# Hybrid transformer step: two feed-forwards, gated recurrence, latent attention, paged decode

A Trainium2 kernel in Tile, and a series of changes to it. Each change is traced through the code, then its result is given.

The kernel keeps 544 token columns as two halves of 256 and 288 and runs a feed-forward layer, a mixing layer with recurrent and attention heads, and a second feed-forward layer. Weights stream in through `wraw`, are split into high and low float32r parts, and are multiplied by `mm3` as three matmuls per pair into PSUM tiles of the tag `acc`. Large activations live in one-buffer tags of the pool `act`, such as `uha`, `hb` and `q0`, and each tag is used by several tiles in turn. A tile takes its slot at its first write, and that write waits until every accessor of the previous holder is done. Python generators such as `project`, `value`, `ffn` and `decode` are advanced with `next` so that independent work is interleaved in the code.

## The inputs

The reference program's inputs, by name, type and shape:

~~~text
x_prompt: float32 [1, 512, 1024]
x_sample: float32 [8, 4, 1024]
cache_kv_latent: float32 [1, 320, 128, 256]
cache_k_rope: float32 [1, 320, 128, 64]
state_hgrn: float32 [1, 8, 4, 128, 128]
page_table: int32 [8, 32]
hgrn_lb_logits: float32 [2, 512]
norm_g: float32 [1, 6, 1024]
w_ffn_gate: float32 [1, 2, 1024, 2816]
w_ffn_up: float32 [1, 2, 1024, 2816]
w_ffn_down: float32 [1, 2, 2816, 1024]
w_in: float32 [1, 1024, 3136]
q_norm_g: float32 [1, 768]
w_q_up: float32 [1, 768, 4, 192]
kv_norm_g: float32 [1, 256]
w_kv_up: float32 [1, 256, 4, 256]
hg_norm_g: float32 [1, 128]
w_out: float32 [1, 1024, 1024]
~~~

## The kernel

This version passes the check below. Parts that the changes do not touch are left out, as marked.

~~~python
import numpy as np
from contextlib import ExitStack, contextmanager
import concourse.bass as bass
import concourse.tile as tile
from concourse import mybir
from concourse._compat import with_exitstack
F32 = mybir.dt.float32
F32R = mybir.dt.float32r
BF16 = mybir.dt.bfloat16
I32 = mybir.dt.int32
U8 = mybir.dt.uint8
AF = mybir.ActivationFunctionType
ALU = mybir.AluOpType
AX = mybir.AxisListType
P = 128
D = 1024
KD = D // P
TP = 512
NB = 8
NT = 4
TS = NB * NT
T = TP + TS
HS = (256, T - 256)
HM = max(HS)
DFF = 2816
NF = DFF // P
FCH = (((0, 8), (8, 7), (15, 7)), ((0, 6), (6, 6), (12, 5), (17, 5)))
NH = 4
R = 256
RD = 64
QL = 768
KQ = QL // P
PAST = 4096
PAGE = 128
NPG = PAST // PAGE
ROWS = 8
NBLK = PAST * NB // (P * ROWS)
EPS = 1e-6
SCALE = 1.0 / float(np.sqrt(192.0))
NEG = -1e30
STAG = 4
PJ, PJU = ((0, 0, 0, 0), (2, 2, 2, 9)), 0
NPS, PRT = {"ps": 4, "acc": 4, "pr": 1}, "ps"
USQ, PPOOL = (), 2
JOBS = (0, 1, 2, 6, 7, 8, 3, 4, 5)
CQ, NST = (0, 0, 0, 0, 3), 3
FILL = (3, (6,), 8)
PTB, PEB, QNB = 2, 2, 1
QB, DRATE = 1, 0.8
KHB, STB = 2, 1
NAT_D, NAT_N = 8, 8
POOL_D, POOL_M, POOL_N, POOL_E, POOL_F = 4, 4, 4, 0, 4
LEVELS = (64, 32, 16, 8, 4, 2, 1)
C_ID, C_COS, C_SIN, C_RST, C_CAUS, C_NEW, C_VB, C_P8 = np.cumsum([0, 128, T, T, T, 128, TS, NB]).tolist()
C_W = C_P8 + 1
V_QG, V_KVG, V_HGG, V_LB = 48, 54, 56, 57
V_N = 65
def _constants():
# ... lines 59 to 61 left out
    pos = np.concatenate([np.arange(TP), PAST + np.tile(np.arange(NT), NB)]).astype(np.float32)
    half = RD // 2
    inv = np.power(np.float32(10000.0), -np.arange(half, dtype=np.float32) / np.float32(half)).astype(np.float32)
    ang = pos[None, :] * inv[p % half][:, None]
# ... lines 66 to 84 left out
def hybrid_step_kernel(
    ctx: ExitStack,
    tc: tile.TileContext,
    x_p, x_s, pool_c, pool_r, state, ptl, vecs, w_g, w_u, w_d, w_in, w_q, w_kv, w_o, cf, cm,
    y_p, y_s, ckv_p, kr_p, st_p, ckv_s, kr_s, st_s,
):
    nc = tc.nc
    sb = ctx.enter_context(tc.tile_pool(name="sb", bufs=1))
    act = ctx.enter_context(tc.tile_pool(name="act", bufs=1))
    pp = ctx.enter_context(tc.tile_pool(name="pp", bufs=1, space=bass.MemoryType.PSUM))
    dr = ctx.enter_context(tc.tile_pool(name="dr", bufs=1, space=bass.MemoryType.DRAM))
    cur = [sb]
    nc.scalar.preload_act_table_set("natural_log_exp_and_others")
    halves = (slice(0, HS[0]), slice(HS[0], T))
    BOTH = (0, 1)
    def mk(shape, dt, tag, bufs=1, pool=None):
        return (pool or cur[-1]).tile(shape, dt, name=tag, tag=tag, bufs=bufs)
    @contextmanager
    def scope(name):
        with tc.tile_pool(name=name, bufs=1, reuse_waits="tile") as p_:
            cur.append(p_)
            yield p_
            cur.pop()
    def ps(name, tag="ps"):
        return pp.tile([P, 512], F32, name=name, tag=tag, bufs=NPS[tag])
    def f32(ap):
        return ap.bitcast(F32)
    def actslot(name, x, dt=F32, shape=None):
        return mk(shape or [P, KD, HS[x]], dt, name + "ab"[x], pool=act)
    ident = mk([P, P], F32, "ident")
    nc.scalar.dma_start(ident, cf[:, C_ID : C_ID + P])
    h = [actslot("h", x) for x in BOTH]
    def hslices(lo, n):
        out = []
        for x in BOTH:
            o = halves[x].start
            a, b = max(lo, o), min(lo + n, halves[x].stop)
            if a < b:
                out.append((x, slice(a - o, b - o), slice(a - lo, b - lo)))
        return out
# ... lines 125 to 151 left out
    with scope("cst"):
# ... lines 153 to 180 left out
        nc.vector.tensor_copy(newb, cb[:, P:])
        mskf = mk([P, len(LEVELS) + 1, P], F32, "mskf")
        nc.scalar.dma_start(mskf, cm)
        nc.gpsimd.tensor_copy(msk, mskf)
    def gcol(j):
        return gv[:, j : j + 1]
    def split(hi, lo, src):
        nc.scalar.copy(hi, src)
        nc.vector.tensor_tensor(lo, src, f32(hi), op=ALU.subtract)
    def tmp(tag, n, bufs=2, pool=sb):
        return mk([P, HM], F32, tag, bufs, pool=pool)[:, :n]
    def sumsq_pe(srcs):
        n = srcs[0].shape[-1]
        pr = ps("pr", PRT)
        for k, s in enumerate(srcs):
            q = tmp("sq1", n)
            nc.scalar.activation(q, s, AF.Square)
            nc.tensor.matmul(pr[:, :n], ones, q, start=k == 0, stop=k == len(srcs) - 1)
        return pr[:, :n]
    def sumsq(srcs, eng=None):
        n = srcs[0].shape[-1]
        acc = tmp("ssq", n)
        for k, s in enumerate(srcs):
            if k == 0:
                nc.scalar.activation(acc, s, AF.Square)
            else:
                q = tmp("sq1", n)
                nc.scalar.activation(q, s, AF.Square)
                (eng or nc.vector).tensor_tensor(acc, acc, q, op=ALU.add)
        return allsum(acc)
    def allsum(acc):
        pr = ps("pr", PRT)
        n = acc.shape[-1]
        nc.tensor.matmul(pr[:, :n], ones, acc, start=True, stop=True)
        return pr[:, :n]
    def rstd(out, ss, n, r=None):
        t = tmp("rs_t", out.shape[-1])
        if r is None:
            nc.scalar.activation(t, ss, AF.Ln, scale=1.0 / n, bias=epst)
            nc.scalar.activation(out, t, AF.Exp, scale=-0.5)
        else:
            nc.vector.tensor_tensor(t, r, r, op=ALU.mult)
            nc.vector.scalar_tensor_tensor(t, ss, 1.0 / n, t, op0=ALU.mult, op1=ALU.mult)
            nc.scalar.activation(t, t, AF.Ln, scale=1.0, bias=epst)
            nc.scalar.activation(t, t, AF.Exp, scale=-0.5)
            nc.vector.tensor_tensor(out, t, r, op=ALU.mult)
    def scaled_split(hi, lo, src, g):
        nc.scalar.mul(hi, src, g)
        nc.vector.scalar_tensor_tensor(lo, src, g, f32(hi), op0=ALU.mult, op1=ALU.subtract)
    def make_u(norm, x):
        h_ = actslot("uh", x, F32R)
        l_ = actslot("ul", x, F32R)
        r = tmp("rn" + "ab"[x], HS[x], 1)
        for k in range(KD):
            scaled_split(h_[:, k], l_[:, k], h[x][:, k], gcol(norm * 8 + k))
        rstd(r, (sumsq_pe if norm in USQ else sumsq)([h[x][:, k] for k in range(KD)]), D)
        return h_, l_, r
    wcnt = [0, 0]
    def weight(srcs, kt, bufs=0):
        w = mk([P, 8, P], F32, "wraw", 3, pool=sb)
        if bufs:
            wh = mk([P, 8, P], F32R, "whx", STAG, pool=st)
            wl = mk([P, 8, P], F32R, "wlx", STAG, pool=st)
        else:
            wh = mk([P, 8, P], F32R, "wh", 2, pool=sb)
            wl = mk([P, 8, P], F32R, "wl", 2, pool=sb)
        n = P // len(srcs)
        for i, s in enumerate(srcs):
            nc.sync.dma_start(w[:, :kt, i * n : (i + 1) * n], s)
        wcnt[0] += 1
        nc.scalar.copy(wh[:, :kt], w[:, :kt])
        eng = nc.gpsimd if wcnt[1] and wcnt[0] % POOL_D < wcnt[1] else nc.vector
        eng.tensor_tensor(wl[:, :kt], w[:, :kt], f32(wh[:, :kt]), op=ALU.subtract)
        return wh, wl, kt
    def mm3(out, pairs):
        n = 0
        last = 3 * len(pairs) - 1
        for (ah, al), (bh, bl) in pairs:
            for a, b in ((ah, bh), (ah, bl), (al, bh)):
                nc.tensor.matmul(out, a, b, start=n == 0, stop=n == last)
                n += 1
    def gemm(wt, act_):
        wh, wl, kt = wt
        acc = ps("acc", "acc")
        n = act_[0].shape[-1]
        mm3(acc[:, :n], [((wh[:, k], wl[:, k]), (act_[0][:, k], act_[1][:, k])) for k in range(kt)])
        return acc[:, :n]
    def wcols(w, k0, kt, c0, n=P):
        return w[k0 * P : (k0 + kt) * P, c0 : c0 + n].rearrange("(k p) f -> p k f", p=P)
    def scale_sq(acc, mT, d, g, norm):
        q = acc if d == 0 else tmp("sq1", acc.shape[-1])
        nc.scalar.activation(q, mT[:, d], AF.Square)
        if d:
            nc.vector.tensor_tensor(acc, acc, q, op=ALU.add)
        nc.scalar.mul(mT[:, d], mT[:, d], g[:, norm * 8 + d : norm * 8 + d + 1])
    def post(x, mT, acc, r):
        s = tmp("s_post", HS[x])
        rstd(s, allsum(acc), D, r)
        yield
        for k in range(0, KD, 2):
            ks = slice(k, k + 2)
            eng = nc.gpsimd if KD - k <= PPOOL else nc.vector
            eng.tensor_tensor(mT[:, ks], mT[:, ks], s[:, None, :].broadcast_to([P, 2, HS[x]]), op=ALU.mult)
            eng.tensor_tensor(h[x][:, ks], h[x][:, ks], mT[:, ks], op=ALU.add)
    def sigmoid(out, z):
        nc.scalar.activation(out, z, AF.Exp, scale=-1.0)
        nc.scalar.activation(out, out, AF.Ln, bias=ones[:, :1])
        nc.scalar.activation(out, out, AF.Exp, scale=-1.0)
    def ffn(i, n_pre, n_post, xs, after=None, pre=None):
        pool = cur[-1]
        yield
        u = pre or {x: make_u(n_pre, x) for x in xs}
        r2 = {}
        for x in xs:
            r2[x] = u[x][2]
        yield
        mT = {x: actslot("m", x) for x in xs}
        ends = []
        for c, (f0, nf) in enumerate(FCH[i]):
            hh = {x: mk([P, FCH[i][0][1], HS[x]], F32R, "hh" + "ab"[x], pool=pool) for x in xs}
            hl = {x: mk([P, FCH[i][0][1], HS[x]], F32R, "hl" + "ab"[x], pool=pool) for x in xs}
            for j in range(nf):
                f = f0 + j
                wg_ = weight([wcols(w_g[i], 0, KD, f * P)], KD)
                ga = {x: gemm(wg_, u[x]) for x in xs}
                wu_ = weight([wcols(w_u[i], 0, KD, f * P)], KD)
                up = {x: gemm(wu_, u[x]) for x in xs}
                for x in xs:
                    s = tmp("sil", HS[x], 3, pool)
                    t = tmp("sit", HS[x], 2, pool)
                    nc.vector.tensor_tensor(s, ga[x], r2[x], op=ALU.mult)
                    sigmoid(t, s)
                    nc.vector.tensor_tensor(s, s, t, op=ALU.mult)
                    nc.vector.tensor_tensor(s, s, up[x], op=ALU.mult)
                    split(hh[x][:, j], hl[x][:, j], s)
                yield
            last = c == len(FCH[i]) - 1
            if last:
                sacc = {x: tmp("ssm" + "ab"[x], HS[x], 1, pool) for x in xs}
            groups = [(d,) for d in range(KD)] if not last or len(xs) == 1 else [(d,) for d in range(KD - STAG)] + [tuple(range(KD - STAG, KD))]
            for grp in groups:
                wts = {d: weight([wcols(w_d[i], f0, nf, d * P)], nf, bufs=len(grp) > 1) for d in grp}
                for x in xs:
                    for d in grp:
                        acc = gemm(wts[d], (hh[x], hl[x]))
                        if c == 0:
                            nc.scalar.copy(mT[x][:, d], acc)
                        else:
                            nc.vector.tensor_tensor(mT[x][:, d], mT[x][:, d], acc, op=ALU.add)
                        if last:
                            scale_sq(sacc[x], mT[x], d, gq, n_post)
                    if last and grp is groups[-1]:
                        ends.append((x, post(x, mT[x], sacc[x], u[x][2])))
                        next(ends[-1][1])
                yield
        for x, p in ends:
            next(p, None)
            if after:
                after(x)
    stg = ExitStack()
    st = stg.enter_context(tc.tile_pool(name="st", bufs=1, side="right", reuse_waits="tile"))
    with scope("ffn0"):
        U = [None, None]
        hsp = [dr.tile([P, KD, HS[x]], F32, name="hsp%d" % x, tag="hsp%d" % x) for x in BOTH]
        def pre_mix(x):
            nc.sync.dma_start(hsp[x], h[x])
            U[x] = make_u(2, x)
# ... lines 348 to 351 left out
    def unspill(x):
        h[x] = mk([P, KD, HS[x]], F32, ("q0", "hb")[x], pool=act)
        nc.sync.dma_start(h[x], hsp[x])
    dK = ctx.enter_context(tc.tile_pool(name="dk", bufs=1))
# ... lines 356 to 358 left out
    q2 = qsT.rearrange("p j b t h -> p j (b t h)")
    def project(x):
        unspill(x)
        oh = actslot("uh", x, F32R)
        ol = actslot("ul", x, F32R)
        for k in range(KD):
            split(oh[:, k], ol[:, k], oT[x][:, k])
        yield
        mT = actslot("m", x)
        sacc = tmp("ssp", HS[x], 1, dK)
        for d in range(KD):
            acc = gemm(weight([wcols(w_o, 0, KD, d * P)], KD), (oh, ol))
            nc.scalar.copy(mT[:, d], acc)
            scale_sq(sacc, mT, d, gv, 3)
            yield
        yield from post(x, mT, sacc, None)
    def store(x):
        for i in range(5):
            n = P if i < 4 else TS
            for x_, src, dst in hslices(i * P, n):
                if x_ != x:
                    continue
                m = src.stop - src.start
                yt = mk([P, D], F32, "yt", 2)
                for q in range(2):
                    py = ps("py")
                    for k in range(4):
                        nc.tensor.transpose(py[:m, k * P : (k + 1) * P], h[x][:, 4 * q + k, src], ident)
                    nc.scalar.copy(yt[:m, q * 512 : (q + 1) * 512], py[:m])
                nc.sync.dma_start(y_p[i * P + dst.start : i * P + dst.stop, :] if i < 4 else y_s, yt[:m])
    with scope("mix") as mx_:
        Kh = mk([P, 3, T], F32R, "ha", pool=act)
        zkv = mk([P, 3, T], F32, "hb", pool=act)
        zc, krz = zkv[:, :2], zkv[:, 2]
        trig = mk([P, NH * HS[1]], F32, "trig")[:, : 2 * T].rearrange("p (i t) -> p i t", i=2)
        nc.scalar.dma_start(trig, cf[:, C_COS : C_COS + 2 * T].rearrange("p (i t) -> p i t", i=2))
        cosT, sinT = trig[:, 0], trig[:, 1]
        Cnh = mk([P, 4, R], F32R, "Cnh")
        Cnl = mk([P, 4, R], F32R, "Cnl")
        q0 = mk([P, 2, KQ, HS[0]], F32R, "q0", pool=act)
        q1 = mk([P, 2, KQ, HS[1]], F32R, "q1")
        qh, ql = (q0[:, 0], q1[:, 0]), (q0[:, 1], q1[:, 1])
        s_q = [mk([P, HS[x]], F32, "s_q%d" % x) for x in BOTH]
        def zgemm(srcs):
            w = weight(srcs, KD)
            return [gemm(w, U[x]) for x in BOTH]
        def cq(j, a, x):
            scaled_split(qh[x][:, j], ql[x][:, j], a, gcol(V_QG + j))
            q = tmp("sq1", HS[x])
            nc.scalar.activation(s_q[x] if j == 0 else q, a, AF.Square)
            if j:
                nc.vector.tensor_tensor(s_q[x], s_q[x], q, op=ALU.add)
        def kvz(j, a, x):
            nc.scalar.copy(zkv[:, j, halves[x]], a)
        def job(i):
            if i < KQ:
                return [wcols(w_in, 0, KD, 2048 + i * P)], cq, i
            i -= KQ
            if i < 2:
                return [wcols(w_in, 0, KD, 2816 + i * P)], kvz, i
            return [wcols(w_in, 0, KD, 3072, RD)] * 2, kvz, i
        jobs = iter(JOBS)
        def more(n):
            for i in [i for _, i in zip(range(n), jobs)]:
                srcs, ev, j = job(i)
                for x, a in enumerate(zgemm(srcs)):
                    ev(j, a, x)
        first = [(weight(srcs, KD, True), ev, j) for srcs, ev, j in (job(next(jobs)) for _ in range(NST))]
        for x in BOTH:
            for w, ev, j in first:
                ev(j, gemm(w, U[x]), x)
        stg.close()
        def rope(dst, src):
            sw = mk([P, T], F32, "rp_sw")
            for a in range(4):
                b = a ^ 1
                nc.scalar.copy(sw[32 * a : 32 * a + 32], src[32 * b : 32 * b + 32])
            nc.vector.tensor_tensor(sw, sw, sinT, op=ALU.mult)
            nc.vector.tensor_tensor(dst, src, cosT, op=ALU.mult)
            nc.vector.tensor_tensor(dst, dst, sw, op=ALU.add)
        def hgrn(hd):
            def zcol(z, off):
                a = zgemm([wcols(w_in, 0, KD, off + hd * P)])
                for x, hs in enumerate(halves):
                    nc.vector.tensor_tensor(z[:, hs], a[x], U[x][2], op=ALU.mult)
            q = mk([P, T], F32, "g_q", 2)
            sg = mk([P, T], F32, "g_sg")
            zcol(q, 0)
            sigmoid(sg, q)
            nc.vector.tensor_tensor(q, q, sg, op=ALU.mult)
            f = mk([P, T], F32, "g_f", 2)
# ... lines 450 to 473 left out
            A = mk([P, 4, P], F32, "g_A")
# ... lines 475 to 477 left out
            for l, m in enumerate(LEVELS + (0,)):
                if m:
                    n = (T if m <= 2 else TP) // (2 * m)
                    E = mk([P, T], F32, "g_E", 2)
                    X = mk([P, T], F32, "g_X", 2)
                    def v4(t):
                        return t[:, : n * 2 * m].rearrange("p (n t m) -> p n t m", t=2, m=m)
# ... lines 485 to 524 left out
            S = None
            for c in range(4):
# ... lines 527 to 537 left out
                S = S2
# ... lines 539 to 567 left out
        with scope("at2"):
# ... lines 569 to 575 left out
            Q = [(qh[x], ql[x]) for x in BOTH]
            with scope("kv"):
# ... lines 578 to 602 left out
                more(9)
                for x in BOTH:
                    rstd(s_q[x], allsum(s_q[x]), QL, U[x][2])
                for g in range(2):
                    w = weight([wq[:, :, 2 * g + i, P:] for i in range(2)], KQ)
                    a = [gemm(w, Q[x]) for x in BOTH]
                    qz = mk([P, T], F32, "qz")
                    for x, hs in enumerate(halves):
                        nc.vector.tensor_tensor(qz[:, hs], a[x], s_q[x], op=ALU.mult)
                    qr = mk([P, T], F32, "qr")
                    rope(qr, qz)
                    split(qrh[:, g], qrl[:, g], qr)
                    for i in range(2):
                        nc.scalar.copy(qsT[0:RD, 2, :, :, 2 * g + i], qr[i * RD : (i + 1) * RD, TP:].rearrange("p (b t) -> p b t", b=NB))
                cna = mk([P, 5, R + RD], F32, "uha", pool=act)
                for i in range(5):
                    n = P if i < 4 else TS
                    po = ps("po")
                    for j, (s, m) in enumerate(((ckT[:, 0], P), (ckT[:, 1], P), (krT[0:RD], RD))):
                        nc.tensor.transpose(po[:n, j * P : j * P + m], s[:, i * P : i * P + n], ident[:m, :m])
                    cn = cna[:, i]
                    nc.scalar.copy(cn[:n], po[:n, : R + RD])
                    if i < 4:
                        split(Cnh[:, i], Cnl[:, i], cn[:, :R])
                    else:
                        nc.vector.tensor_copy(cns, cn[:n, :R])
                    dst = (ckv_p[i * P : (i + 1) * P], kr_p[i * P : (i + 1) * P]) if i < 4 else (ckv_s, kr_s)
                    nc.sync.dma_start(dst[0], cn[:n, :R])
                    nc.sync.dma_start(dst[1], cn[:n, R:])
                for j in range(2):
                    nc.vector.tensor_copy(kss[:, j], ckT[:, j, TP:])
                nc.vector.tensor_copy(kss[0:RD, 2], krT[0:RD, TP:])
            att = ExitStack()
            att.enter_context(scope("at3"))
            qlt = {}
            qnb = mk([P, NH, HS[1]], F32, "trig", pool=mx_)
            def prep(hd):
                w = weight([wq[:, :, hd, :P]], KQ)
                a = [gemm(w, Q[x]) for x in BOTH]
                qn = tmp("qn", HS[0], QNB, cur[-1])
                nc.vector.tensor_tensor(qn, a[0], s_q[0], op=ALU.mult)
                nc.vector.tensor_tensor(qnb[:, hd], a[1], s_q[1], op=ALU.mult)
                absorb(hd, 0, qn)
            def absorb(hd, x, qn):
                n = HS[x]
                qnh = mk([P, HM], F32R, "qnh", QNB)[:, :n]
                qnl = mk([P, HM], F32R, "qnl", QNB)[:, :n]
                split(qnh, qnl, qn)
                if hd % 2 == 0:
                    qlt[x, hd // 2] = actslot(("ul", "uh")[hd // 2], 1, F32R, [P, 2, 2, 2, n])
                qlr = qlt[x, hd // 2][:, hd % 2]
                for j in range(2):
                    a = ps("acc", "acc")
                    js = slice(j * P, (j + 1) * P)
                    mm3(a[:, :n], [((ukh[:, hd, js], ukl[:, hd, js]), (qnh, qnl))])
                    split(qlr[:, 0, j], qlr[:, 1, j], a[:, :n])
                    if x == 1:
                        nc.scalar.copy(qsT[:, j, :, :, hd], a[:, n - TS : n].rearrange("p (b t) -> p b t", b=NB))
            def soft(hd, x):
                qlr = qlt[x, hd // 2][:, hd % 2]
                qlh, qll = qlr[:, 0], qlr[:, 1]
                r0 = (hd % 2) * RD
                q0 = 2 * x
                ss, pes = {}, {}
                for qt in (q0, q0 + 1):
                    qs = slice(qt * P, (qt + 1) * P)
                    ls = slice((qt - q0) * P, (qt - q0 + 1) * P)
                    N = (qt + 1) * P
                    s = ss[qt] = ps("s")
                    n = 0
                    for j in range(3):
                        if j < 2:
                            qq = (qlh[:, j, ls], qll[:, j, ls])
                            kk = (Kh[:, j, :N], Kl[:, j, :N])
                        else:
                            qq = (qrh[r0 : r0 + RD, hd // 2, qs], qrl[r0 : r0 + RD, hd // 2, qs])
                            kk = (Kh[r0 : r0 + RD, 2, :N], Kl[r0 : r0 + RD, 2, :N])
                        for a_, b_ in ((0, 0), (0, 1), (1, 0)):
                            nc.tensor.matmul(s[:, :N], qq[a_], kk[b_], start=n == 0, stop=False, skip_group_check=True)
                            n += 1
                    nc.tensor.matmul(s[:, qt * P : N], idb, causb, start=False, stop=True, skip_group_check=True)
                for qt in (q0, q0 + 1):
                    N = (qt + 1) * P
                    s = ss[qt]
                    mx = mk([P, 1], F32, "mx", 2, pool=sb)
                    nc.vector.tensor_reduce(mx, s[:, :N], axis=AX.X, op=ALU.max)
                    nc.vector.tensor_scalar_mul(mx, mx, -SCALE)
                    pe = pes[qt] = mk([P, TP], F32, "pe", PEB)
                    sm = mk([P, 1], F32, "sm", 2, pool=sb)
                    nc.scalar.activation(pe[:, :N], s[:, :N], AF.Exp, scale=SCALE, bias=mx, accum_out=sm)
                    nc.vector.reciprocal(sm, sm)
                    nc.vector.tensor_scalar_mul(pe[:, :N], pe[:, :N], sm)
                return pes
            def value(hd, x, pes):
                q0 = 2 * x
                PTh = mk([P, 4, 2 * P], F32R, "PTh", PTB)
                PTl = mk([P, 4, 2 * P], F32R, "PTl", PTB)
                for qt in (q0, q0 + 1):
                    tp = ps("tp")
                    for k in range(qt + 1):
                        nc.tensor.transpose(tp[:, k * P : (k + 1) * P], pes[qt][:, k * P : (k + 1) * P], ident)
                    ds = slice((qt - q0) * P, (qt - q0 + 1) * P)
                    split(PTh[:, : qt + 1, ds], PTl[:, : qt + 1, ds], tp.rearrange("p (k t) -> p k t", k=4)[:, : qt + 1])
                olh = mk([P, 2, 2 * P], F32R, "olh")
                oll = mk([P, 2, 2 * P], F32R, "oll")
                for j in range(2):
                    o = ps("o")
                    n = 0
                    js = slice(j * P, (j + 1) * P)
                    for k in range(q0 + 2):
                        lo = P if k == q0 + 1 else 0
                        for a_, b_ in ((Cnh, PTh), (Cnh, PTl), (Cnl, PTh)):
                            nc.tensor.matmul(o[:, lo : 2 * P], a_[:, k, js], b_[:, k, lo:], start=n == 0, stop=n == 3 * q0 + 5, skip_group_check=True)
                            n += 1
                    split(olh[:, j], oll[:, j], o[:, : 2 * P])
                yield
                o = ps("o")
                mm3(o[:, : 2 * P], [((uvh[:, j, hd], uvl[:, j, hd]), (olh[:, j], oll[:, j])) for j in range(2)])
                nc.scalar.copy(oT[x][:, NH + hd, : 2 * P], o[:, : 2 * P])
            pend = []
            def flush():
                for g in pend:
                    next(g, None)
                pend.clear()
            def attend(hd, x, mid=None):
                sv = soft(hd, x)
                if mid:
                    mid()
                flush()
                v = value(hd, x, sv)
                next(v)
                pend.append(v)
            for hd in range(NH):
                prep(hd)
            for hd in range(NH):
                attend(hd, 0, (lambda: absorb(hd - 2, 1, qnb[:, hd - 2])) if hd >= 2 else None)
            flush()
            pj = project(0)
            next(pj)
            def mid(hd):
                if hd < 2:
                    absorb(hd + 2, 1, qnb[:, hd + 2])
                for _ in range(PJ[0][hd]):
                    next(pj, None)
            for hd in range(NH):
                attend(hd, 1, lambda: mid(hd))
                for _ in range(PJ[1][hd]):
                    next(pj, None)
            if PJU:
                u4 = make_u(4, 0)
            flush()
            if not PJU:
                u4 = make_u(4, 0)
            att.close()
    def start(g):
        next(g)
        return g
    ffa = ExitStack()
    ffa.enter_context(scope("ffa"))
    gb = ffn(1, 4, 5, (0,), pre={0: u4})
    next(gb)
    with scope("dec"):
        o3 = mk([P, 3, 2, P], F32, "o3")
        L3 = mk([P, 3, P], F32, "L3")
        m3 = mk([P, 3, P], F32, "m3")
        qbd = [mk([P, 10, P], F32R, "qbd%d" % i) for i in range(QB)]
        for q in qbd:
            nc.gpsimd.memset(f32(q), 0.0)
        qrep = mk([P, 10, P], F32, "qrep")
        cbs = mk([P, 2, 2, 2, R], F32R, "cbs"), mk([P, 2, 2, 2, R], F32R, "hb", pool=act)
        cbuf = [cbs[i % 2][:, i // 2] for i in range(4)]
        def decode_prep():
            for j in range(10):
                for g in range(4):
                    src = q2[(j % 4) * 32 : (j % 4) * 32 + 32, j // 4]
                    if g % 2:
                        nc.scalar.copy(qrep[g * 32 : g * 32 + 32, j], src)
                    else:
                        nc.vector.tensor_copy(qrep[g * 32 : g * 32 + 32, j], src)
        def decode_new():
            s = ps("s")
            for j in range(3):
                kk = P if j < 2 else RD
                nc.tensor.matmul(s[:, :TS], q2[:kk, j], kss[:kk, j], start=j == 0, stop=False)
            nc.tensor.matmul(s[:, :TS], idb, newb, start=False, stop=True)
            mx = mk([P, 1], F32, "mx", 2, pool=sb)
            nc.vector.tensor_reduce(mx, s[:, :TS], axis=AX.X, op=ALU.max)
            mxb = mk([P, 2, P], F32, "mxb")
            nc.vector.tensor_copy(mxb[:, 0], mx.broadcast_to([P, P]))
            mxs = mk([P, 1], F32, "mxs")
            nc.vector.tensor_scalar_mul(mxs, mx, -SCALE)
            pn = mk([P, TS], F32, "pn")
            sm = mk([P, 1], F32, "sm", 2, pool=sb)
            nc.scalar.activation(pn, s[:, :TS], AF.Exp, scale=SCALE, bias=mxs, accum_out=sm)
            nc.vector.tensor_copy(mxb[:, 1], sm.broadcast_to([P, P]))
            b_ = ps("b")
            for i in range(2):
                nc.tensor.matmul(b_[:, i * P : (i + 1) * P], mxb[:, i], ident, start=True, stop=True)
            nc.vector.tensor_copy(m3[:, 2], b_[:, :P])
            nc.vector.tensor_copy(L3[:, 2], b_[:, P : 2 * P])
            tp = ps("tp")
            nc.tensor.transpose(tp[:TS, :P], pn, ident)
            pnT = mk([TS, P], F32, "pnT")
            nc.vector.tensor_copy(pnT, tp[:TS, :P])
            o = ps("o")
            for j in range(2):
                nc.tensor.matmul(o[:, j * P : (j + 1) * P], cns[:, j * P : (j + 1) * P], pnT, start=True, stop=True)
            nc.vector.tensor_copy(o3[:, 2], o.rearrange("p (j q) -> p j q", j=4)[:, :2])
        slots = ("uhb", "ulb", "ha")
        def decode():
            for b in range(NB):
                q = qbd[b % QB]
                bs = slice(b * 16, b * 16 + 16)
                for g in range(4):
                    gs = slice(g * 32, g * 32 + 32)
                    split(q[gs, :, g * 32 : g * 32 + 16], q[gs, :, g * 32 + 16 : g * 32 + 32], qrep[gs, :, bs])
                for i in range(2):
                    s = ps("s")
                    craws = []
                    for g in range(2):
                        blk = 4 * b + 2 * i + g
                        craw = mk([P, ROWS, R], F32, slots[blk % 3], pool=act)
                        craws.append(craw)
                        rraw = mk([P, ROWS, RD], F32, "rraw", 2)
                        off = bass.IndirectOffsetOnAxis(ap=idx[:, blk : blk + 1], axis=0)
                        nc.gpsimd.indirect_dma_start(craw.rearrange("p a r -> p (a r)"), None, pool_c, off)
                        nc.gpsimd.indirect_dma_start(rraw.rearrange("p a r -> p (a r)"), None, pool_r, off)
                        native = (4 * b + 2 * i + g) % NAT_D < NAT_N
                        kh = mk([P, ROWS, 10, 32], F32 if native else F32R, "kh", KHB)
                        if native:
                            nc.vector.transpose(kh[:, :, :8].rearrange("p a j k -> p a (j k)"), craw)
# ... lines 834 to 891 left out
        def decode_end():
# ... lines 893 to 903 left out
            nc.vector.reciprocal(mM, mM)
            nc.vector.tensor_tensor(m3, m3, mM[:, None, :].broadcast_to([P, 3, P]), op=ALU.mult)
            for i in range(3):
                nc.vector.tensor_tensor(o3[:, i], o3[:, i], m3[:, i : i + 1].broadcast_to([P, 2, P]), op=ALU.mult)
            nc.vector.tensor_tensor(o3[:, 0], o3[:, 0], o3[:, 1], op=ALU.add)
            nc.vector.tensor_tensor(o3[:, 0], o3[:, 0], o3[:, 2], op=ALU.add)
            ov = o3[:, 0].rearrange("p j (b t h) -> p j h (b t)", b=NB, t=NT)
            o = ps("o")
            for hd in range(NH):
                for j in range(2):
                    nc.tensor.matmul(o[:, hd * TS : (hd + 1) * TS], uvf[:, j, hd], ov[:, j, hd], start=j == 0, stop=j == 1)
            nc.vector.tensor_copy(oT[1][:, NH:, HS[1] - TS :], o[:, :P].rearrange("p (h t) -> p h t", h=NH))
        wcnt[1] = POOL_N
        decode_prep()
        decode_new()
        ga = decode()
        na, nb = 4 * 16, int((22 + 32) * DRATE)
        ia = ib = 0
        while ia < na:
            if ia * nb <= ib * na:
                next(ga, None)
                ia += 1
            else:
                next(gb, None)
                ib += 1
        for _ in ga:
            pass
        decode_end()
    wcnt[1] = POOL_E
    def tail_a():
        yield from gb
        store(0)
    with scope("fin"):
        gB = ffn(1, 4, 5, (1,))
        next(gB)
        ta = tail_a()
        def fill(n):
            for _ in range(n):
                next(ta, None)
        gp = project(1)
        next(gp)
        fill(FILL[0])
        for d, _ in enumerate(gp):
            fill(d in FILL[1])
        next(gB)
        wcnt[1] = POOL_F
        fill(FILL[2])
        wcnt[1] = POOL_E
        for _ in ta:
            pass
        for _ in gB:
            pass
        store(1)
    ffa.close()
_OUTS = [
    ((TP, D), (1, TP, D)), ((TS, D), (NB, NT, D)),
    ((TP, R), (1, 1, TP, R)), ((TP, RD), (1, 1, TP, RD)), ((NH, P, P), (1, 1, NH, P, P)),
    ((TS, R), (1, NB, NT, R)), ((TS, RD), (1, NB, NT, RD)), ((NB, NH, P, P), (1, NB, NH, P, P)),
]
def _arrays(inputs):
# ... lines 964 to 984 left out
def kernel(**inputs):
# ... lines 986 to 990 left out
    args = [nc.dram_tensor(n, a.shape, mybir.dt.from_np(a.dtype), kind="ExternalInput").ap() for n, a in arrays.items()]
    for i, (shape, _) in enumerate(_OUTS):
        args.append(nc.dram_tensor(f"out_{i}", shape, F32, kind="ExternalOutput").ap())
# ... lines 994 to 998 left out
~~~

## The check

Each version is built for the chip and then run in the instruction-level simulator with its race detector on. The run must end, and the outputs must be finite and agree with the reference within bounds. A version can fail by a data race (a PSUM bank conflict among them), a semaphore race, a deadlock, NaN or inf, wrong values, a read of memory that it has not written, or a refusal by the build. The simulator fills memory that was never written with NaN and refuses most reads of bytes that still belong to an earlier tile. Tile gives a tile its slot at its first write; tiles of one tag take their slots in the order in which the code first writes them, while other ready work may be reordered; a deadlock over slots is found when the kernel is built.

## Change 1, to the kernel above

~~~diff
--- before.py
+++ after.py
@@ -386,11 +386,11 @@
                         nc.tensor.transpose(py[:m, k * P : (k + 1) * P], h[x][:, 4 * q + k, src], ident)
                     nc.scalar.copy(yt[:m, q * 512 : (q + 1) * 512], py[:m])
                 nc.sync.dma_start(y_p[i * P + dst.start : i * P + dst.stop, :] if i < 4 else y_s, yt[:m])
-    with scope("mix") as mx_:
+    with scope("mix"):
         Kh = mk([P, 3, T], F32R, "ha", pool=act)
         zkv = mk([P, 3, T], F32, "hb", pool=act)
         zc, krz = zkv[:, :2], zkv[:, 2]
-        trig = mk([P, NH * HS[1]], F32, "trig")[:, : 2 * T].rearrange("p (i t) -> p i t", i=2)
+        trig = mk([P, 2, T], F32, "trig")
         nc.scalar.dma_start(trig, cf[:, C_COS : C_COS + 2 * T].rearrange("p (i t) -> p i t", i=2))
         cosT, sinT = trig[:, 0], trig[:, 1]
         Cnh = mk([P, 4, R], F32R, "Cnh")
@@ -436,6 +436,10 @@
             nc.vector.tensor_tensor(sw, sw, sinT, op=ALU.mult)
             nc.vector.tensor_tensor(dst, src, cosT, op=ALU.mult)
             nc.vector.tensor_tensor(dst, dst, sw, op=ALU.add)
+        def sigmoid(out, z):
+            nc.scalar.activation(out, z, AF.Exp, scale=-1.0)
+            nc.scalar.activation(out, out, AF.Ln, bias=ones[:, :1])
+            nc.scalar.activation(out, out, AF.Exp, scale=-1.0)
         def hgrn(hd):
             def zcol(z, off):
                 a = zgemm([wcols(w_in, 0, KD, off + hd * P)])
@@ -614,13 +618,12 @@
                     split(qrh[:, g], qrl[:, g], qr)
                     for i in range(2):
                         nc.scalar.copy(qsT[0:RD, 2, :, :, 2 * g + i], qr[i * RD : (i + 1) * RD, TP:].rearrange("p (b t) -> p b t", b=NB))
-                cna = mk([P, 5, R + RD], F32, "uha", pool=act)
                 for i in range(5):
                     n = P if i < 4 else TS
                     po = ps("po")
                     for j, (s, m) in enumerate(((ckT[:, 0], P), (ckT[:, 1], P), (krT[0:RD], RD))):
                         nc.tensor.transpose(po[:n, j * P : j * P + m], s[:, i * P : i * P + n], ident[:m, :m])
-                    cn = cna[:, i]
+                    cn = mk([P, R + RD], F32, "cn", 2)
                     nc.scalar.copy(cn[:n], po[:n, : R + RD])
                     if i < 4:
                         split(Cnh[:, i], Cnl[:, i], cn[:, :R])
@@ -635,18 +638,14 @@
             att = ExitStack()
             att.enter_context(scope("at3"))
             qlt = {}
-            qnb = mk([P, NH, HS[1]], F32, "trig", pool=mx_)
-            def prep(hd):
+            def prep(hd, x):
                 w = weight([wq[:, :, hd, :P]], KQ)
-                a = [gemm(w, Q[x]) for x in BOTH]
-                qn = tmp("qn", HS[0], QNB, cur[-1])
-                nc.vector.tensor_tensor(qn, a[0], s_q[0], op=ALU.mult)
-                nc.vector.tensor_tensor(qnb[:, hd], a[1], s_q[1], op=ALU.mult)
-                absorb(hd, 0, qn)
-            def absorb(hd, x, qn):
+                a = gemm(w, Q[x])
                 n = HS[x]
+                qn = tmp("qn", n, 1, cur[-1])
                 qnh = mk([P, HM], F32R, "qnh", QNB)[:, :n]
                 qnl = mk([P, HM], F32R, "qnl", QNB)[:, :n]
+                nc.vector.tensor_tensor(qn, a, s_q[x], op=ALU.mult)
                 split(qnh, qnl, qn)
                 if hd % 2 == 0:
                     qlt[x, hd // 2] = actslot(("ul", "uh")[hd // 2], 1, F32R, [P, 2, 2, 2, n])
@@ -733,15 +732,15 @@
                 next(v)
                 pend.append(v)
             for hd in range(NH):
-                prep(hd)
+                prep(hd, 0)
             for hd in range(NH):
-                attend(hd, 0, (lambda: absorb(hd - 2, 1, qnb[:, hd - 2])) if hd >= 2 else None)
+                attend(hd, 0, (lambda: prep(hd - 2, 1)) if hd >= 2 else None)
             flush()
             pj = project(0)
             next(pj)
             def mid(hd):
                 if hd < 2:
-                    absorb(hd + 2, 1, qnb[:, hd + 2])
+                    prep(hd + 2, 1)
                 for _ in range(PJ[0][hd]):
                     next(pj, None)
             for hd in range(NH):
~~~

The query projection is done separately for each half by `prep(hd, x)`, without the stored `qnb`, the transposed rows go to a two-buffer tile `cn` in place of `cna`, and `sigmoid` is defined again. Two things are to be checked: whether `prep(hd + 2, 1)`, issued after `project(0)` takes slot `q0`, reads only live tiles, and whether each `cn` buffer is rewritten only after its DMAs have read it.

`prep(hd, 1)` reads `Q[1]`, which is `q1[:, 0]` and `q1[:, 1]` under the tag `q1`, and `s_q[1]`. Of the two, slot `q0` backs `Q[0]` alone, whose last readers are the four `prep(hd, 0)` calls in the loop above `pj = project(0)`. The DMA of `unspill(0)` into that slot waits for their matmuls. For heads 2 and 3 of half 1, `qlt` takes `uhb` from `qlt[0, 1]`, read by `soft(2, 0)` and `soft(3, 0)`, both earlier in the code. The late projections therefore read only live tiles.

`cn` has two buffers and five turns, so turn 2 takes the buffer of turn 0. Its first write, `nc.scalar.copy(cn[:n], po[:n, : R + RD])`, waits for every accessor of the older tile, two DMAs included. The Trainium skill's page "DMA: Bandwidth & Descriptors" says that only the full count of 16 shows a DMA to be complete. Neither DMA needs a later `cn`, so the wait ends. The second `sigmoid` has the same three activations as the first.

Verdict: it passes the check.

Result: the version passed the check.

## Change 2, on top of change 1

~~~diff
--- before.py
+++ after.py
@@ -386,7 +386,7 @@
                         nc.tensor.transpose(py[:m, k * P : (k + 1) * P], h[x][:, 4 * q + k, src], ident)
                     nc.scalar.copy(yt[:m, q * 512 : (q + 1) * 512], py[:m])
                 nc.sync.dma_start(y_p[i * P + dst.start : i * P + dst.stop, :] if i < 4 else y_s, yt[:m])
-    with scope("mix"):
+    with scope("mix") as mx_:
         Kh = mk([P, 3, T], F32R, "ha", pool=act)
         zkv = mk([P, 3, T], F32, "hb", pool=act)
         zc, krz = zkv[:, :2], zkv[:, 2]
@@ -436,10 +436,6 @@
             nc.vector.tensor_tensor(sw, sw, sinT, op=ALU.mult)
             nc.vector.tensor_tensor(dst, src, cosT, op=ALU.mult)
             nc.vector.tensor_tensor(dst, dst, sw, op=ALU.add)
-        def sigmoid(out, z):
-            nc.scalar.activation(out, z, AF.Exp, scale=-1.0)
-            nc.scalar.activation(out, out, AF.Ln, bias=ones[:, :1])
-            nc.scalar.activation(out, out, AF.Exp, scale=-1.0)
         def hgrn(hd):
             def zcol(z, off):
                 a = zgemm([wcols(w_in, 0, KD, off + hd * P)])
@@ -618,12 +614,13 @@
                     split(qrh[:, g], qrl[:, g], qr)
                     for i in range(2):
                         nc.scalar.copy(qsT[0:RD, 2, :, :, 2 * g + i], qr[i * RD : (i + 1) * RD, TP:].rearrange("p (b t) -> p b t", b=NB))
+                cna = mk([P, 5, R + RD], F32, "uha", pool=act)
                 for i in range(5):
                     n = P if i < 4 else TS
                     po = ps("po")
                     for j, (s, m) in enumerate(((ckT[:, 0], P), (ckT[:, 1], P), (krT[0:RD], RD))):
                         nc.tensor.transpose(po[:n, j * P : j * P + m], s[:, i * P : i * P + n], ident[:m, :m])
-                    cn = mk([P, R + RD], F32, "cn", 2)
+                    cn = cna[:, i]
                     nc.scalar.copy(cn[:n], po[:n, : R + RD])
                     if i < 4:
                         split(Cnh[:, i], Cnl[:, i], cn[:, :R])
~~~

The transposed latent rows go back to one tile `cna` in the `act` slot `uha`, the second definition of `sigmoid` is removed, and the `mix` pool is again bound to `mx_`. Two things are to be checked: whether every matmul that reads `U[0]` from `uha` is issued before `cna` is first written, and whether the output DMAs from `cna` finish before `project(0)` writes `oh` there.

`U[0]` holds its high part in `uha`, and its matmul readers are `gemm(w, U[x])` in the `first` loop and in `zgemm`. The call `more(9)` empties the iterator `jobs`, since `zip(range(n), jobs)` ends with it. Below that call the printed block uses `gemm(w, Q[x])`, and of `U[x]` only `U[x][2]`, which is the tile `rna` or `rnb` in `sb`. The first write of `cna` is the `nc.scalar.copy` of turn 0, further down. It waits for the release of `U[0]`'s tile, which depends on all those matmuls.

Ten DMAs read `cna`, two in each of five turns, and they stand in the code before `project(0)`. `oh = actslot("uh", x, F32R)` is the next tile of `uha`, and its first write in `split` waits until all accessors of `cna`, those ten included, are done. In turn 4 only 32 rows are written, and the same 32 are read. The `sigmoid` that remains has the same body, and binding `mx_` issues no instruction.

Verdict: it passes the check.

Result: the version passed the check.

## Change 3, to the kernel above

~~~diff
--- before.py
+++ after.py
@@ -39,13 +39,15 @@
 SCALE = 1.0 / float(np.sqrt(192.0))
 NEG = -1e30
 STAG = 4
-PJ, PJU = ((0, 0, 0, 0), (2, 2, 2, 9)), 0
+PJ, DORD = (0, 0, 0, 0, 2, 2, 2, 2), "jdjun"
+DP = 6
+PJ0, LOOK = 4, 1
 NPS, PRT = {"ps": 4, "acc": 4, "pr": 1}, "ps"
 USQ, PPOOL = (), 2
 JOBS = (0, 1, 2, 6, 7, 8, 3, 4, 5)
 CQ, NST = (0, 0, 0, 0, 3), 3
 FILL = (3, (6,), 8)
-PTB, PEB, QNB = 2, 2, 1
+PTB, PEB, QNB = 1, 2, 2
 QB, DRATE = 1, 0.8
 KHB, STB = 2, 1
 NAT_D, NAT_N = 8, 8
@@ -289,7 +291,7 @@
     def ffn(i, n_pre, n_post, xs, after=None, pre=None):
         pool = cur[-1]
         yield
-        u = pre or {x: make_u(n_pre, x) for x in xs}
+        u = {x: make_u(n_pre, x) for x in xs} if pre is None else pre
         r2 = {}
         for x in xs:
             r2[x] = u[x][2]
@@ -396,7 +398,7 @@
         Cnh = mk([P, 4, R], F32R, "Cnh")
         Cnl = mk([P, 4, R], F32R, "Cnl")
         q0 = mk([P, 2, KQ, HS[0]], F32R, "q0", pool=act)
-        q1 = mk([P, 2, KQ, HS[1]], F32R, "q1")
+        q1 = mk([P, 2, KQ, HS[1]], F32R, "q1", pool=dK)
         qh, ql = (q0[:, 0], q1[:, 0]), (q0[:, 1], q1[:, 1])
         s_q = [mk([P, HS[x]], F32, "s_q%d" % x) for x in BOTH]
         def zgemm(srcs):
@@ -724,61 +726,63 @@
                 for g in pend:
                     next(g, None)
                 pend.clear()
-            def attend(hd, x, mid=None):
-                sv = soft(hd, x)
-                if mid:
-                    mid()
+            for hd in range(NH):
+                prep(hd)
+            dq = mk([P, 2, KQ * HS[1]], F32R, "q1", pool=dK)
+            qbd = [dq[:, 0, : 10 * P].rearrange("p (j q) -> p j q", j=10)]
+            qrep = f32(dq[:, 1, : 10 * P]).rearrange("p (j q) -> p j q", j=10)
+            nc.gpsimd.memset(f32(qbd[0]), 0.0)
+            def decode_prep():
+                for j in range(10):
+                    for g in range(4):
+                        src = q2[(j % 4) * 32 : (j % 4) * 32 + 32, j // 4]
+                        if g % 2:
+                            nc.scalar.copy(qrep[g * 32 : g * 32 + 32, j], src)
+                        else:
+                            nc.vector.tensor_copy(qrep[g * 32 : g * 32 + 32, j], src)
+            def qsplit(b):
+                q = qbd[b % QB]
+                bs = slice(b * 16, b * 16 + 16)
+                for g in range(4):
+                    gs = slice(g * 32, g * 32 + 32)
+                    split(q[gs, :, g * 32 : g * 32 + 16], q[gs, :, g * 32 + 16 : g * 32 + 32], qrep[gs, :, bs])
+            heads = [(hd, x) for x in BOTH for hd in range(NH)]
+            pe_ = [soft(*heads[i]) for i in range(LOOK)]
+            pj = None
+            for i, (hd, x) in enumerate(heads):
+                if i + LOOK < len(heads):
+                    pe_.append(soft(*heads[i + LOOK]))
+                k = i + LOOK - 2
+                if 0 <= k < NH:
+                    absorb(k, 1, qnb[:, k])
                 flush()
-                v = value(hd, x, sv)
+                if i == PJ0:
+                    pj = project(0)
+                    next(pj)
+                v = value(hd, x, pe_[i])
                 next(v)
                 pend.append(v)
-            for hd in range(NH):
-                prep(hd)
-            for hd in range(NH):
-                attend(hd, 0, (lambda: absorb(hd - 2, 1, qnb[:, hd - 2])) if hd >= 2 else None)
+                if i == DP:
+                    decode_prep()
+                    qsplit(0)
+                for _ in range(PJ[i]):
+                    next(pj, None)
             flush()
-            pj = project(0)
-            next(pj)
-            def mid(hd):
-                if hd < 2:
-                    absorb(hd + 2, 1, qnb[:, hd + 2])
-                for _ in range(PJ[0][hd]):
-                    next(pj, None)
-            for hd in range(NH):
-                attend(hd, 1, lambda: mid(hd))
-                for _ in range(PJ[1][hd]):
-                    next(pj, None)
-            if PJU:
-                u4 = make_u(4, 0)
-            flush()
-            if not PJU:
-                u4 = make_u(4, 0)
             att.close()
     def start(g):
         next(g)
         return g
     ffa = ExitStack()
     ffa.enter_context(scope("ffa"))
-    gb = ffn(1, 4, 5, (0,), pre={0: u4})
+    u4 = {}
+    gb = ffn(1, 4, 5, (0,), pre=u4)
     next(gb)
     with scope("dec"):
         o3 = mk([P, 3, 2, P], F32, "o3")
         L3 = mk([P, 3, P], F32, "L3")
         m3 = mk([P, 3, P], F32, "m3")
-        qbd = [mk([P, 10, P], F32R, "qbd%d" % i) for i in range(QB)]
-        for q in qbd:
-            nc.gpsimd.memset(f32(q), 0.0)
-        qrep = mk([P, 10, P], F32, "qrep")
         cbs = mk([P, 2, 2, 2, R], F32R, "cbs"), mk([P, 2, 2, 2, R], F32R, "hb", pool=act)
         cbuf = [cbs[i % 2][:, i // 2] for i in range(4)]
-        def decode_prep():
-            for j in range(10):
-                for g in range(4):
-                    src = q2[(j % 4) * 32 : (j % 4) * 32 + 32, j // 4]
-                    if g % 2:
-                        nc.scalar.copy(qrep[g * 32 : g * 32 + 32, j], src)
-                    else:
-                        nc.vector.tensor_copy(qrep[g * 32 : g * 32 + 32, j], src)
         def decode_new():
             s = ps("s")
             for j in range(3):
@@ -813,9 +817,8 @@
             for b in range(NB):
                 q = qbd[b % QB]
                 bs = slice(b * 16, b * 16 + 16)
-                for g in range(4):
-                    gs = slice(g * 32, g * 32 + 32)
-                    split(q[gs, :, g * 32 : g * 32 + 16], q[gs, :, g * 32 + 16 : g * 32 + 32], qrep[gs, :, bs])
+                if b:
+                    qsplit(b)
                 for i in range(2):
                     s = ps("s")
                     craws = []
@@ -914,11 +917,18 @@
                     nc.tensor.matmul(o[:, hd * TS : (hd + 1) * TS], uvf[:, j, hd], ov[:, j, hd], start=j == 0, stop=j == 1)
             nc.vector.tensor_copy(oT[1][:, NH:, HS[1] - TS :], o[:, :P].rearrange("p (h t) -> p h t", h=NH))
         wcnt[1] = POOL_N
-        decode_prep()
-        decode_new()
         ga = decode()
+        for d in DORD:
+            if d == "n":
+                decode_new()
+            elif d == "j":
+                next(pj, None)
+            elif d == "u":
+                u4[0] = make_u(4, 0)
+            else:
+                next(ga)
         na, nb = 4 * 16, int((22 + 32) * DRATE)
-        ia = ib = 0
+        ia, ib = DORD.count("d"), 0
         while ia < na:
             if ia * nb <= ib * na:
                 next(ga, None)
~~~

Each `soft` is issued one head ahead of `value`, `qbd` and `qrep` move into the slot of `q1`, and the end of `project(0)` and `make_u(4, 0)` move into the decode phase. Two things are to be checked: whether `value` can free the two `pe` slots that the `soft` written before it needs, and whether every read of `q1` precedes the first write of `dq`.

Each `soft` writes two `pe` tiles and `PEB` is 2, so `soft(*heads[i + LOOK])` meets both slots held by head i. Its scores fill two of the four `ps` slots, and its first `Exp` waits. `value` for head i reads `pe` tiles that are already complete. In tag order the one `o` tile of `flush`, if any, and then its two `tp` tiles follow the scores; they use the other two `ps` slots in turn, and the copy of that `o` to `oT` is ready work that frees its slot. The previous `PTh` was read before that head's `yield`, and `flush` has consumed `olh`. These transposes are ready work, so they may go ahead of the waiting `Exp`; the first frees one `pe` slot and the second the other.

`q1` and `dq` share the tag `q1` in `dK`. The matmuls on `Q[1]` end with the fourth `prep(hd)`, above `dq`. The first write of `dq` is the `memset`, which waits for them; `soft`, `absorb` and `value` read `qlt`, `qrh` and `qnb`. Each half of `dq` has 1728 columns, of which 1280 are used, and `dK` outlives `mix`. In `DORD` both `j` steps precede `u`, so `make_u(4, 0)` sees the finished `h[0]`.

Verdict: it passes the check.

Result: the version passed the check.

## Change 4, on top of change 3

~~~diff
--- before.py
+++ after.py
@@ -665,7 +665,9 @@
                 qlh, qll = qlr[:, 0], qlr[:, 1]
                 r0 = (hd % 2) * RD
                 q0 = 2 * x
-                ss, pes = {}, {}
+                ss = {}
+                pe_t = mk([P, 896], F32, "pe", PEB)
+                pes = {q0: pe_t[:, : (q0 + 1) * P], q0 + 1: pe_t[:, (q0 + 1) * P : (2 * q0 + 3) * P]}
                 for qt in (q0, q0 + 1):
                     qs = slice(qt * P, (qt + 1) * P)
                     ls = slice((qt - q0) * P, (qt - q0 + 1) * P)
@@ -689,7 +691,7 @@
                     mx = mk([P, 1], F32, "mx", 2, pool=sb)
                     nc.vector.tensor_reduce(mx, s[:, :N], axis=AX.X, op=ALU.max)
                     nc.vector.tensor_scalar_mul(mx, mx, -SCALE)
-                    pe = pes[qt] = mk([P, TP], F32, "pe", PEB)
+                    pe = pes[qt]
                     sm = mk([P, 1], F32, "sm", 2, pool=sb)
                     nc.scalar.activation(pe[:, :N], s[:, :N], AF.Exp, scale=SCALE, bias=mx, accum_out=sm)
                     nc.vector.reciprocal(sm, sm)
@@ -750,15 +752,15 @@
             pe_ = [soft(*heads[i]) for i in range(LOOK)]
             pj = None
             for i, (hd, x) in enumerate(heads):
+                if i == PJ0:
+                    pj = project(0)
+                    next(pj)
                 if i + LOOK < len(heads):
                     pe_.append(soft(*heads[i + LOOK]))
                 k = i + LOOK - 2
                 if 0 <= k < NH:
                     absorb(k, 1, qnb[:, k])
                 flush()
-                if i == PJ0:
-                    pj = project(0)
-                    next(pj)
                 v = value(hd, x, pe_[i])
                 next(v)
                 pend.append(v)
~~~

Both probability tiles of a head become slices of one 896-column tile `pe_t`, and the start of `project(0)` moves to the top of the iteration `i == PJ0`, ahead of `soft`, `absorb` and `flush`. Two things are to be checked: whether the two slices in `pes` are disjoint and inside `pe_t` for both halves, and whether all of `oT[0]` is written before `project(0)` splits it.

For x = 0, `q0` is 0 and `pes` holds columns 0 to 127 and 128 to 383. For x = 1, `q0` is 2 and the slices are 0 to 383 and 384 to 895. The widths 128, 256, 384 and 512 equal `N` for each `qt`, so the slices are disjoint and end inside 896 columns.

Entry 3 of `heads` is (3, 0). In iteration 3, `next(v)` stops its `value` at the `yield`, and `pend.append(v)` keeps the rest. That rest holds the write `nc.scalar.copy(oT[x][:, NH + hd, : 2 * P], o[:, : 2 * P])`, here `oT[0][:, 7]`. In iteration 4, `PJ0` matches and `next(pj)` now comes first. It runs `split(oh[:, k], ol[:, k], oT[x][:, k])` for k from 0 to 7, while `flush()` stands below it.

At k = 7 the read precedes the only write of that head's 256 columns, so no dependency holds it back. Those bytes have not been written for `oT[0]`, whose allocation is among the lines left out, so they hold what was there before. A chip would project those leftovers as head 3.

Verdict: it reads memory that it has not written, or goes out of bounds.

Result: the version read memory that it had not written, or went out of bounds.

~~~text
RuntimeError: Attempt to read data for sbuf tensor ma_4705 (id: 408) accessed memory that's potentially conflicting with
  - ma_298 (line 103, id: 58)
~~~

## Change 5, on top of change 1

~~~diff
--- before.py
+++ after.py
@@ -39,17 +39,14 @@
 SCALE = 1.0 / float(np.sqrt(192.0))
 NEG = -1e30
 STAG = 4
-PJ, PJU = ((0, 0, 0, 0), (2, 2, 2, 9)), 0
-NPS, PRT = {"ps": 4, "acc": 4, "pr": 1}, "ps"
-USQ, PPOOL = (), 2
 JOBS = (0, 1, 2, 6, 7, 8, 3, 4, 5)
-CQ, NST = (0, 0, 0, 0, 3), 3
-FILL = (3, (6,), 8)
+CQ, NST = (0, 0, 0, 0, 2), 5
+FILL = (3, 0, 8)
 PTB, PEB, QNB = 2, 2, 1
 QB, DRATE = 1, 0.8
 KHB, STB = 2, 1
 NAT_D, NAT_N = 8, 8
-POOL_D, POOL_M, POOL_N, POOL_E, POOL_F = 4, 4, 4, 0, 4
+POOL_D, POOL_M, POOL_N, POOL_E = 4, 4, 4, 0
 LEVELS = (64, 32, 16, 8, 4, 2, 1)
 C_ID, C_COS, C_SIN, C_RST, C_CAUS, C_NEW, C_VB, C_P8 = np.cumsum([0, 128, T, T, T, 128, TS, NB]).tolist()
 C_W = C_P8 + 1
@@ -94,7 +91,8 @@
     pp = ctx.enter_context(tc.tile_pool(name="pp", bufs=1, space=bass.MemoryType.PSUM))
     dr = ctx.enter_context(tc.tile_pool(name="dr", bufs=1, space=bass.MemoryType.DRAM))
     cur = [sb]
-    nc.scalar.preload_act_table_set("natural_log_exp_and_others")
+    def table(name):
+        tc.keep_in_program_order(nc.scalar.preload_act_table_set(name))
     halves = (slice(0, HS[0]), slice(HS[0], T))
     BOTH = (0, 1)
     def mk(shape, dt, tag, bufs=1, pool=None):
@@ -106,7 +104,7 @@
             yield p_
             cur.pop()
     def ps(name, tag="ps"):
-        return pp.tile([P, 512], F32, name=name, tag=tag, bufs=NPS[tag])
+        return pp.tile([P, 512], F32, name=name, tag=tag, bufs=4)
     def f32(ap):
         return ap.bitcast(F32)
     def actslot(name, x, dt=F32, shape=None):
@@ -189,15 +187,7 @@
         nc.vector.tensor_tensor(lo, src, f32(hi), op=ALU.subtract)
     def tmp(tag, n, bufs=2, pool=sb):
         return mk([P, HM], F32, tag, bufs, pool=pool)[:, :n]
-    def sumsq_pe(srcs):
-        n = srcs[0].shape[-1]
-        pr = ps("pr", PRT)
-        for k, s in enumerate(srcs):
-            q = tmp("sq1", n)
-            nc.scalar.activation(q, s, AF.Square)
-            nc.tensor.matmul(pr[:, :n], ones, q, start=k == 0, stop=k == len(srcs) - 1)
-        return pr[:, :n]
-    def sumsq(srcs, eng=None):
+    def sumsq(srcs):
         n = srcs[0].shape[-1]
         acc = tmp("ssq", n)
         for k, s in enumerate(srcs):
@@ -206,10 +196,10 @@
             else:
                 q = tmp("sq1", n)
                 nc.scalar.activation(q, s, AF.Square)
-                (eng or nc.vector).tensor_tensor(acc, acc, q, op=ALU.add)
+                nc.vector.tensor_tensor(acc, acc, q, op=ALU.add)
         return allsum(acc)
     def allsum(acc):
-        pr = ps("pr", PRT)
+        pr = ps("pr")
         n = acc.shape[-1]
         nc.tensor.matmul(pr[:, :n], ones, acc, start=True, stop=True)
         return pr[:, :n]
@@ -233,7 +223,7 @@
         r = tmp("rn" + "ab"[x], HS[x], 1)
         for k in range(KD):
             scaled_split(h_[:, k], l_[:, k], h[x][:, k], gcol(norm * 8 + k))
-        rstd(r, (sumsq_pe if norm in USQ else sumsq)([h[x][:, k] for k in range(KD)]), D)
+        rstd(r, sumsq([h[x][:, k] for k in range(KD)]), D)
         return h_, l_, r
     wcnt = [0, 0]
     def weight(srcs, kt, bufs=0):
@@ -279,20 +269,16 @@
         yield
         for k in range(0, KD, 2):
             ks = slice(k, k + 2)
-            eng = nc.gpsimd if KD - k <= PPOOL else nc.vector
-            eng.tensor_tensor(mT[:, ks], mT[:, ks], s[:, None, :].broadcast_to([P, 2, HS[x]]), op=ALU.mult)
-            eng.tensor_tensor(h[x][:, ks], h[x][:, ks], mT[:, ks], op=ALU.add)
-    def sigmoid(out, z):
-        nc.scalar.activation(out, z, AF.Exp, scale=-1.0)
-        nc.scalar.activation(out, out, AF.Ln, bias=ones[:, :1])
-        nc.scalar.activation(out, out, AF.Exp, scale=-1.0)
-    def ffn(i, n_pre, n_post, xs, after=None, pre=None):
+            nc.vector.tensor_tensor(mT[:, ks], mT[:, ks], s[:, None, :].broadcast_to([P, 2, HS[x]]), op=ALU.mult)
+            nc.vector.tensor_tensor(h[x][:, ks], h[x][:, ks], mT[:, ks], op=ALU.add)
+    def ffn(i, n_pre, n_post, xs, after=None):
         pool = cur[-1]
         yield
-        u = pre or {x: make_u(n_pre, x) for x in xs}
+        u = {x: make_u(n_pre, x) for x in xs}
         r2 = {}
         for x in xs:
-            r2[x] = u[x][2]
+            r2[x] = tmp("rh" + "ab"[x], HS[x], 1, pool)
+            nc.vector.tensor_scalar_mul(r2[x], u[x][2], 0.5)
         yield
         mT = {x: actslot("m", x) for x in xs}
         ends = []
@@ -309,13 +295,14 @@
                     s = tmp("sil", HS[x], 3, pool)
                     t = tmp("sit", HS[x], 2, pool)
                     nc.vector.tensor_tensor(s, ga[x], r2[x], op=ALU.mult)
-                    sigmoid(t, s)
-                    nc.vector.tensor_tensor(s, s, t, op=ALU.mult)
+                    nc.scalar.activation(t, s, AF.Tanh)
+                    nc.vector.scalar_tensor_tensor(s, t, 1.0, s, op0=ALU.add, op1=ALU.mult)
                     nc.vector.tensor_tensor(s, s, up[x], op=ALU.mult)
                     split(hh[x][:, j], hl[x][:, j], s)
                 yield
             last = c == len(FCH[i]) - 1
             if last:
+                table("natural_log_exp_and_others")
                 sacc = {x: tmp("ssm" + "ab"[x], HS[x], 1, pool) for x in xs}
             groups = [(d,) for d in range(KD)] if not last or len(xs) == 1 else [(d,) for d in range(KD - STAG)] + [tuple(range(KD - STAG, KD))]
             for grp in groups:
@@ -738,27 +725,20 @@
             flush()
             pj = project(0)
             next(pj)
-            def mid(hd):
-                if hd < 2:
-                    prep(hd + 2, 1)
-                for _ in range(PJ[0][hd]):
+            for hd in range(NH):
+                attend(hd, 1, (lambda: prep(hd + 2, 1)) if hd < 2 else None)
+                for _ in range(2):
                     next(pj, None)
-            for hd in range(NH):
-                attend(hd, 1, lambda: mid(hd))
-                for _ in range(PJ[1][hd]):
-                    next(pj, None)
-            if PJU:
-                u4 = make_u(4, 0)
             flush()
-            if not PJU:
-                u4 = make_u(4, 0)
+            for _ in pj:
+                pass
             att.close()
     def start(g):
         next(g)
         return g
     ffa = ExitStack()
     ffa.enter_context(scope("ffa"))
-    gb = ffn(1, 4, 5, (0,), pre={0: u4})
+    gb = ffn(1, 4, 5, (0,))
     next(gb)
     with scope("dec"):
         o3 = mk([P, 3, 2, P], F32, "o3")
@@ -942,12 +922,10 @@
         gp = project(1)
         next(gp)
         fill(FILL[0])
-        for d, _ in enumerate(gp):
-            fill(d in FILL[1])
+        for _ in gp:
+            fill(FILL[1])
         next(gB)
-        wcnt[1] = POOL_F
         fill(FILL[2])
-        wcnt[1] = POOL_E
         for _ in ta:
             pass
         for _ in gB:
~~~

The feed-forward gate uses `Tanh` on a halved `r2`, table loads go through `table`, `NST` becomes 5, several options are removed, and `project(0)` is drained before `ffa`. Two things are to be checked: whether the `NST` weights in `first` can all be written to the `STAG` buffers of `whx` and `wlx` ahead of their `gemm` calls, and whether each activation runs with a table set holding its function.

The list `first` calls `weight(srcs, KD, True)` five times, for jobs 0, 1, 2, 6 and 7, and each call writes one `whx` and one `wlx` tile out of `STAG` = 4 buffers. All five calls precede the first `gemm`. The loop then has x outside, so five `gemm` calls with `U[0]` come before any with `U[1]`, and each writes a new `acc` tile.

The fifth `nc.scalar.copy(wh[:, :kt], w[:, :kt])` needs a `whx` slot while four of four are held. Job 0's tile is freed only after its `gemm` with `U[1]`. That call writes the sixth `acc` tile, which must be first written after the fifth. The fifth `acc` tile belongs to the fifth weight with `U[0]`, whose matmuls read the `whx` tile that is still waiting. The circle is closed, and the build finds it.

The table sets add no fault: the Trainium skill's page "ScalarE: Activation LUTs" says a back-end pass puts a load before every activation that needs one. `Tanh` on the halved gate gives the same gate function.

Verdict: it deadlocks.

Result: the version deadlocked.

~~~text
DeadlockException: Deadlock detected!
Tile whx_4667 (needed by I-4670, InstTensorCopy from kernel.py::241) is waiting for a slot of tag 'whx' (without tag= or offset=, a tile's tag is its name) of pool 'st' (bufs=4); all of that tag's slots are held by whx_4643, whx_4649, whx_4655, whx_4661.
Tile q0_7933 (needed by I-7934, InstDMACopy from kernel.py::341) is waiting for a slot of tag 'q0' (without tag= or offset=, a tile's tag is its name) of pool 'act' (bufs=1); all of that tag's slots are held by q0_4638.
Tile wh_5096 (needed by I-5099, InstTensorCopy from kernel.py::241) is waiting for a slot of tag 'wh' (without tag= or offset=, a tile's tag is its name) of pool 'sb' (bufs=2); all of that tag's slots are held by wh_4965, wh_5030.
[cut]
~~~
